# A change to a kernel

A Trainium2 kernel in raw Bass. Each change is traced through the code before it is run; then its result is given, and at the end why.

## The inputs

From the reference program:

~~~python
D_MODEL = 1024
BATCH = 1
SEQ = 256
DEPTH = 1
NSA_HEADS = 8
NSA_KV_GROUPS = 2
NSA_HPG = NSA_HEADS // NSA_KV_GROUPS
NSA_HEAD_DIM = 64
CMP_BLOCK = 32
CMP_STRIDE = 16
CMP_HIDDEN = 256
SLC_BLOCK = 64
SLC_COUNT = 16
WINDOW = 512
Q_BLOCK = 128
ROPE_THETA = 500000.0
ROPE_DIM = NSA_HEAD_DIM // 4
RET_HEADS = 4
RET_HEAD_DIM = 128
RET_CHUNK = 128
RET_ROT_BASE = 10000.0
MLP_HIDDEN = 4 * D_MODEL
NORM_EPS = 1e-6
NEG = -1e30
BIG = 1e30
NSA_Q_W = NSA_HEADS * NSA_HEAD_DIM
NSA_KV_W = NSA_KV_GROUPS * NSA_HEAD_DIM
RET_W = RET_HEADS * RET_HEAD_DIM
IN_SIZES = (NSA_Q_W, NSA_KV_W, NSA_KV_W, NSA_KV_W, NSA_KV_W, NSA_KV_W, NSA_KV_W, 3 * NSA_HEADS,
            RET_W, RET_W, RET_W, RET_W, D_MODEL, D_MODEL)
IN_WIDTH = sum(IN_SIZES)
MEM_LEN = 256
EPS = 1e-6
CHUNK = 64
SSD_D_INNER = D_MODEL
SSD_HEAD_DIM = 64
SSD_HEADS = SSD_D_INNER // SSD_HEAD_DIM
SSD_GROUPS = 2
SSD_STATE = 128
SSD_CONV = 4
SSD_CONV_CH = SSD_D_INNER + 2 * SSD_GROUPS * SSD_STATE
DT_MIN = 1e-3
def setup_inputs(seed=0):
    out = dict(first_inputs(seed))
    for name, value in second_inputs(seed + 1).items():
        if name != "x":
            out[name + "_2"] = value
    return out
def setup_inputs(seed=0):
    import zlib
    import numpy as np
    out = dict(_drawn_inputs(seed))
    spreads = {}
    factors = {'norm_mix': 2.808,
     'cmp_pos_k': 8.0,
     'cmp_pos_v': 2.811,
     'norm_mix_2': 2.838,
     'ssd_conv_b_2': 4.543,
     'ssd_norm_2': 5.445,
     'gla_b_a_2': 8.0,
     'gla_norm_2': 8.0,
     'norm_xattn_2': 8.0,
     'norm_mem_2': 8.0,
     'norm_ffn_2': 12.1,
     'norm_final_2': 8.011,
     'ssd_D_2': 8.0}
    for name, (base, spread) in spreads.items():
        noise = np.random.default_rng([zlib.crc32(name.encode()), seed]).standard_normal(out[name].shape)
        drawn = base * np.exp(spread * noise) if base else spread * noise
        out[name] = __import__('jax').numpy.asarray(drawn.astype(out[name].dtype))
    for name, factor in factors.items():
        out[name] = (out[name] * factor).astype(out[name].dtype)
    return out
~~~

## The kernel

This version passes the check below. Parts that the changes do not touch are left out, as marked.

~~~python
import math
from collections import deque, namedtuple
from contextlib import ExitStack
import numpy as np
import concourse.bass as bass
import concourse.mybir as mybir
F32 = mybir.dt.float32
F32R = mybir.dt.float32r
I32 = mybir.dt.int32
ALU = mybir.AluOpType
ACT = mybir.ActivationFunctionType
AX = mybir.AxisListType
P = 128
D = 1024
# ... lines 15 to 23 left out
            norm_ffn_2=8, conv_w=48, conv_b=12, gla_b=4, pe_k=16, pe_v=16)
ROWS = dict(norm_final=1024, norm_final_2=1024, ssd_dt_bias_2=16, ssd_A_log_2=16, ssd_D_2=16)
MIX, MLP, MIX2, MEM, XATTN, FFN = range(6)
SEMS = (
# ... lines 28 to 34 stand in the diff
    "pad", "conv_in", "conv", "silu", "gated", "Aexp", "dt", "soft_e", "soft_exp", "soft_sq", "soft", "a", "a_twice", "narrow", "sel", "cs_hi", "decays", "X", "Xd", "Xd_hi", "Xd_parts", "E",
    "y_sq", "y_sum", "y_rstd", "y_out", "yT_gain", "yT_hi", "yT", "la", "la_min", "la_ln", "bcum", "bexp", "qt", "kt",
    "klast", "khexp", "kh", "dec", "e2", "r", "o_sum", "o_rstd", "o_out", "oT2_hi", "oT2",
    "px_max", "px", "mk_hi", "mk_lo", "mv_hi", "qx_hi", "pxT_hi", "ox_hi", "last_row", "before", "last_sum", "out_act", "out_rows",
# ... lines 39 to 48 left out
    at, out = 0, {}
# ... lines 50 to 53 left out
def bc(v, axis, shape):
    return v.unsqueeze(axis).to_broadcast(shape)
# ... lines 56 to 61 left out
        self.tensor, self.at = tensor, at
# ... lines 63 to 66 left out
def build(nc, a, out):
    with ExitStack() as ctx:
        def sbuf(name, shape, dt=F32):
            return ctx.enter_context(nc.sbuf_tensor(name, shape, dt))
# ... lines 71 to 73 left out
        x, big = sbuf("x", [P, 2, D]), sbuf("big", [P, 2, D])
        w2k, w2v, wa2 = sbuf("w2k", [P, 2, 2, 64]), sbuf("w2v", [P, 2, 64]), sbuf("wa2", [80, 512])
        ident_, junk, half, ssq = sbuf("ident", [P, P]), sbuf("junk", [P, D]), sbuf("half", [P, 16]), sbuf("ssq", [P, 256])
        rows_rstd = sbuf("rows_rstd", [P, 256])
        final_col = sbuf("final_col", [P, 16])
# ... lines 79 to 82 left out
        psum = ctx.enter_context(nc.psum_tensor("ps", [P, 8, 512], F32))
        s = {n: ctx.enter_context(nc.semaphore("s_" + n)) for n in SEMS}
        landed = [ctx.enter_context(nc.semaphore(f"s_landed{i}")) for i in range(RAW)]
        taken = [ctx.enter_context(nc.semaphore(f"s_taken{b}")) for b in range(8)]
# ... lines 87 to 92 left out
        upper, after = const("upper"), const("after")
# ... lines 94 to 104 left out
        xT = pair(0, 8)
        norm_gain = {MIX: "norm_mix", MLP: "norm_mlp", MIX2: "norm_mix_2", MEM: "norm_mem_2",
                     XATTN: "norm_xattn_2", FFN: "norm_ffn_2"}
        sq_of = {MIX: 0, MLP: 1, MIX2: 2, MEM: 3, XATTN: 4, FFN: 5, "final": 6}
        sums = [[[stat(1) for _ in range(2)] for _ in range(2)] for _ in sq_of]
        rstd2 = [stat(2) for _ in sq_of]
        rstd = [[v[:, t:t + 1] for t in range(2)] for v in rstd2]
        zsums = [[stat(1) for _ in range(2)] for _ in range(2)]
        zsq, zboth, zrstd = ([stat(1) for _ in range(2)] for _ in range(3))
        mlp_rstd, x_scale, x_minus = stat(2), stat(2), stat(2)
        gain2 = final_col[:, 8:16]
# ... lines 116 to 222 left out
        tmpg = chunks(big[:, 0, :], 4)
# ... lines 224 to 232 left out
        pxT = [room_r[:, i:i + 2048].rearrange("p (h m n) -> p h m n", h=4, m=2) for i in (0, 2048)]
        oxT = pair(4096, 8)
        xm, xden = stat(8), stat(8)
# ... lines 236 to 243 stand in the diff
        def gives_back(i):
            return tiles[i - PARTS].release if i >= PARTS else 0
        def tensor(e):
            count, uses, fifo, seen = 0, [0] * 8, deque(range(8)), {}
            def need(sem, n):
                if seen.get(id(sem), 0) < n:
                    seen[id(sem)] = n
                    e.wait_ge(sem, n)
            def out_of(*names):
                for name in names:
                    need(taken[where[name].bank], where[name].use)
            def bank():
                b = fifo.popleft()
                uses[b] += 1
                if uses[b] > 1:
                    need(taken[b], uses[b] - 1)
# ... lines 260 to 273 left out
            def ends(inst, name, b):
                where[name] = Group(b, done(inst), uses[b])
# ... lines 276 to 331 left out
            def tm(name, w, c0, cn, hT, ready, ahead=False, first=0):
                K = w.shape[0] // P
# ... lines 334 to 370 left out
            def first_block(name, w):
                own, n = [bank(), bank()], 512
                def product(w_, k0, t, of, part, begins=False, ends_=False):
                    for k in range(k0, k0 + w_.k):
                        last = e.matmul(psum[:, own[t], :], xT[of][:, k, t * P:t * P + P], part[:, k - k0, :],
                                        start=begins and k == 0, stop=ends_ and k == 7)
# ... lines 377 to 395 stand in the diff
                    last = product(w1, 1, t, 0, w1.l)
# ... lines 397 to 406 stand in the diff
                need(s["lo"], w2.i + 1)
                for t in range(2):
                    last = product(w2, 2, t, 0, w2.l)
                w2.release = done(last)
                yield
                for k0 in (4, 6):
                    w_ = weight(w[k0 * P:(k0 + 2) * P, 0:n], 2, n)
                    need(s["hi"], w_.i + 1)
                    for t in range(2):
                        if k0 == 4:
                            need(s["xT_hi"], 3 + t)
# ... lines 418 to 422 left out
                    for t in range(2):
                        if k0 == 4:
                            need(s["xT"], 3 + t)
# ... lines 426 to 434 left out
            def narrow_in_strips():
                b = bank()
                need(s["narrow"], 32)
                out_of(*(("turn", MIX2, t, q) for t, q in BLOCKS))
                for k in range(8):
                    r = 32 * (k % 4)
                    last = e.matmul(psum[r:r + 32, b, 0:256], narrow[:, k, :], big[:, :, k * P:k * P + P],
# ... lines 442 to 463 left out
            def turn(name, ins):
                b = bank()
                need(s["ident"], 1)
                for i, v in enumerate(ins):
                    last = e.transpose(psum[0:v.shape[1], b, i * P:(i + 1) * P], v, ident)
                ends(last, name, b)
# ... lines 470 to 474 left out
            def spread_rstd(n, u):
                b = bank()
                need(s["spread"], n)
                for t in range(2):
                    last = e.transpose(psum[:, b, t * P:t * P + P], rows_rstd[:, t * P:t * P + P], ident)
                ends(last, ("spread", u), b)
# ... lines 481 to 502 left out
            def after_residual(u, name, first):
                units = lead(first, xT, x_ready(u))
# ... lines 505 to 510 left out
            def residual(u, name, gen):
                for n, _ in enumerate(gen):
# ... lines 513 to 518 left out
            def x_ready(u):
                return lambda k, t=1: need(s["xT"], 4 * u + (1 if k < 4 else 3) + t)
            def mixed_ready(u):
                return lambda k, t=1: need(s["mixT"], 4 * u + k // 2 + 1)
            def idle(n):
                zeros = junk[:, 0:P]
                for _ in range(n):
                    group(psum[:, fifo[0], 0:P], [(zeros, zeros)])
# ... lines 527 to 533 stand in the diff
            x_quarter(1)
            w_in = a["w_in"][0]
            units = first_block("qkv", w_in)
            next(units)
            for t in range(2):
                need(s[f"x{t}1"], 16)
                turn_x(MIX, t, 1)
            run(units)
            run(tm("qkv", w_in, 0, 1304, xT, x_ready(MIX), first=1))
            spread_rstd(2, MIX)
            fill = chain(*(tm(name, w_in, c0, 512, xT, x_ready(MIX), True)
                           for name, c0 in (("rq", 1304), ("rk", 1816), ("rg", 2840), ("rv", 2328))),
                         fm("sig", w_in, 3352, 2048, xT, x_ready(MIX)))
# ... lines 547 to 549 left out
            for t in range(2):
                turn(("qT", t), [two_heads(t, 2 * c) for c in range(4)])
# ... lines 552 to 569 left out
            turn("kT", [two_heads(t, at) for at in (KS, KW) for t in range(2)])
            need(s["again"], 1)
            for i, at in enumerate((KC, VC)):
                turn(("win", i), [two_heads(t, at + n) for n in range(2) for t in range(2)])
# ... lines 574 to 1025 left out
        def scalar(e):
# ... lines 1027 to 1033 left out
            def round_tile():
# ... lines 1035 to 1042 left out
                e.activation(t.h, t.raw, ACT.Copy).then_inc(s["hi"], 1)
# ... lines 1044 to 1062 left out
            def emptied(inst, name):
                inst.then_inc(taken[where[name].bank], 1)
            def out_of(name):
                e.wait_ge(taken[where[name].bank], where[name].use)
            def copy_out(dst, src, name, f=ACT.Copy, scale=None):
                full(name)
                emptied(e.activation(dst, src, f, scale=scaled(*scale) if scale else 1.0), name)
            nsum = 0
            def sum_of(v, t, q, u):
                nonlocal nsum
                if nsum >= 2:
                    e.wait_ge(s["sumsq"], nsum - 1)
                h = 512 * (nsum % 2)
                nsum += 1
                e.activation(junk[:, h:h + 512], v[:, t, 512 * q:512 * q + 512], ACT.Square, accum_out=sums[sq_of[u]][t][q],
                             scale=1 / 32).then_inc(s["sumsq"], 1)
            def rounds(u, q, eager=False, ts=(0, 1)):
                for t in ts:
                    name = ("turn", u, t, q)
# ... lines 1082 to 1084 left out
                    e.activation(dst_of[u][0][:, 4 * q:4 * q + 4, t * P:t * P + P],
                                 chunks(big[:, t, 512 * q:512 * q + 512], 4), ACT.Copy).then_inc(s["xT_hi"], 1)
            def mixed(u, sig):
                for q in range(4):
                    full((("second", u), q))
                    e.wait_ge(s["mix"], 4 * u + q + 1)
                    e.activation(mixT[u][0][:, 2 * q:2 * q + 2, :], sig[:, 8 + 2 * q:10 + 2 * q, :], ACT.Copy).then_inc(s["mix_hi"], 1)
            def residual(name, u):
                for q in range(2):
                    for t in range(2):
                        full((name, q, t))
                        if u == "final":
                            out_of((name, q, t))
                            sum_of(x, t, q, u)
                    if u != "final":
                        rounds(u, q, q == 1)
                        if q:
                            until(where["turn", u, 1, 1].at + 1)
# ... lines 1103 to 1111 left out
            for j in range(2):
                c = slice(256 * j, 256 * j + 256)
                e.dma_start(x[:, :, c], xin[:, :, c]).then_inc(s[f"x_quarter{j}"], 16)
            def scaled(u, t):
                if u == MIX2:
                    e.wait_ge(s["zrstd"], t + 1)
                    return zrstd[t]
# ... lines 1119 to 1126 stand in the diff
            quarter_rounded(1)
            round_tile()
            e.dma_start(cols[:, 8:], a["cols"][:, 8:]).then_inc(s["cols"], 16)
            round_tile()
            rounds(MIX, 1, True)
# ... lines 1132 to 1135 left out
            for q in range(2):
                sum_of(x, 0, q, MIX)
# ... lines 1138 to 1141 left out
            for q in range(2):
                sum_of(x, 1, q, MIX)
            def qkv_out(blk):
                for t in range(2):
# ... lines 1146 to 1154 left out
                    copy_out(o, v, ("qkv", blk, t), scale=(MIX, t))
            qkv_out(0)
            qkv_out(1)
            for i, (tab, red) in enumerate(((sin, tmp[2]), (cos, tmp[3]))):
# ... lines 1159 to 1161 left out
            def tm_out(dst, name, blocks, u, f=ACT.Copy):
                for blk in range(blocks):
                    for t in range(2):
# ... lines 1165 to 1167 left out
                        e.activation(dst[:, t, 512 * blk:512 * blk + 512], psum[:, g.bank, :], f,
                                     scale=scaled(u, t)).then_inc(taken[g.bank], 1)
            def projections():
                yield from tm_out(rq, "rq", 1, MIX)
                yield from tm_out(rk, "rk", 1, MIX)
                yield from tm_out(rg, "rg", 1, MIX, ACT.Silu)
                yield from tm_out(rv, "rv", 1, MIX)
# ... lines 1175 to 1194 left out
            e.activation(q_parts[0], qT, ACT.Copy).then_inc(s["qk_hi"], 1)
            out_of("kT")
            e.activation(k_parts[0], kT, ACT.Copy).then_inc(s["qk_hi"], 1)
# ... lines 1198 to 1219 left out
            def scores(p):
# ... lines 1221 to 1227 left out
                for g in range(2):
                    S = halves(psum[:, where["S", p, g].bank, 0:2 * nk])
                    for br in range(2):
                        n = 2 * g + br
                        inst = e.activation(probs_of(p)[:, g, br, :], S[:, br, :], ACT.Exp, bias=nmax[:, p, n:n + 1],
                                            scale=0.125, accum_out=psums[:, p, n:n + 1])
# ... lines 1234 to 1249 left out
            for p in range(8):
# ... lines 1251 to 1259 left out
                if p in (5, 7):
                    t = (p - 5) // 2
                    full(("retT", t))
                    e.activation(retT[0][:, :, t * P:t * P + P], chunks(psum[:, where["retT", t].bank, :], 4),
                                 ACT.Copy).then_inc(s["retT_hi"], 1)
                if p % 4 == 3:
                    t = p // 4
                    full(("O", t))
                    e.activation(nsaT[0][:, :, t * P:t * P + P], chunks(psum[:, where["O", t].bank, :], 4),
                                 ACT.Copy).then_inc(s["oT_hi"], 1)
# ... lines 1270 to 1277 left out
            def sums_rounded(u, q):
                if q in by_sums[u]:
                    n = nth_sums[u][q]
                    e.wait_ge(s["u_sums"], n + 1)
                    e.activation(us[n % 4][0], chunks(u_sums[n % 2], 4), ACT.Copy).then_inc(s["us_hi"], 1)
            def first_copied(u):
                full(("product", u, 1))
                e.activation(joined[:, 0, 256:512], psum[:, where["product", u, 1].bank, 256:512],
                             ACT.Copy).then_inc(s["first_product"], 1)
            def up(q):
# ... lines 1288 to 1299 left out
                e.activation(ups[q % 4][0], r, ACT.Copy).then_inc(s["up_hi"], 1)
# ... lines 1301 to 1306 left out
            for q in range(2):
                for t in range(2):
                    e.wait_ge(s["z"], 2 * q + t + 1)
                    c = slice(512 * q, 512 * q + 512)
                    e.activation(z_squares[:, t, c], z[:, t, c], ACT.Square, accum_out=zsums[t][q], scale=1 / 32).then_inc(s["zsq"], 1)
# ... lines 1312 to 1331 left out
            for t in range(2):
                e.wait_ge(s["zrstd"], t + 1)
                e.activation(x[:, t, :], z[:, t, :], ACT.Copy, scale=rstd[sq_of[MIX2]][t]).then_inc(s["y"], 1)
# ... lines 1335 to 1358 left out
            e.activation(cs, psum[:, where["cs"].bank, 0:256], ACT.Copy).then_inc(s["cs_hi"], 1)
# ... lines 1360 to 1362 left out
            def seg(q):
# ... lines 1364 to 1379 left out
                for t in range(2):
                    out_of(("seg", q, 1))
                    e.activation(E(t, q), E(t, q), ACT.Exp, scale=-1.0).then_inc(s["decays"], 1)
# ... lines 1383 to 1390 left out
            def y_out(t, g):
                full(("yT", t, g))
                e.wait_ge(s["yT_gain"], 2 * g + t + 1)
                e.activation(yT[0][:, 4 * g:4 * g + 4, t * P:t * P + P], chunks(xs[:, t, 512 * g:512 * g + 512], 4),
                             ACT.Copy).then_inc(s["yT_hi"], 1)
# ... lines 1396 to 1399 left out
            e.activation(CB_parts[0], CB[:, :, P:256], ACT.Copy).then_inc(s["Xd_hi"], 1)
            e.wait_ge(s["Xd"], 1)
            e.activation(Xd_parts[0], Xd, ACT.Copy).then_inc(s["Xd_hi"], 1)
# ... lines 1403 to 1418 left out
            e.activation(tmpg, bcum, ACT.Exp, scale=1 / 16).then_inc(s["bexp"], 1)
            e.activation(kt_, bcum, ACT.Exp, scale=-1 / 16).then_inc(s["bexp"], 1)
            until(where["la", 1].at + 5)
            e.wait_ge(s["klast"], 1)
            e.activation(kh, kh, ACT.Exp, scale=1 / 16).then_inc(s["khexp"], 1)
            e.activation(dec.unsqueeze(2), bcum.rearrange("p h (c n) -> p (h c) n", c=4)[:, :, 63:64], ACT.Exp,
                         scale=1 / 16).then_inc(s["dec"], 1)
# ... lines 1426 to 1432 left out
            def o_T(j):
# ... lines 1434 to 1436 left out
                e.activation(oT[0][:, c0:c0 + 4, t * P:t * P + P], chunks(gr[:, t, 512 * (j % 2):512 * (j % 2) + 512], 4),
                             ACT.Copy).then_inc(s["oT2_hi"], 1)
# ... lines 1439 to 1454 left out
            def projections3():
                for q in range(4):
# ... lines 1457 to 1459 left out
                    e.activation(mkT[0][:, 2 * q:2 * q + 2, :], mk[:, 2 * q:2 * q + 2, :], ACT.Copy).then_inc(s["mk_hi"], 1)
                for blk in range(2):
                    for t in range(2):
# ... lines 1463 to 1465 left out
                        e.activation(mv[0][:, t, 512 * blk:512 * blk + 512], psum[:, g.bank, :], ACT.Copy,
                                     scale=scaled(MEM, t)).then_inc(s["mv_hi"], 1)
            put_behind(projections3())
            for q in range(4):
                full(("qx", q))
                e.activation(qx[:, 2 * q:2 * q + 2, :], halves(psum[:, where["qx", q].bank, :]), ACT.Copy).then_inc(s["qx_hi"], 1)
            for h in range(4):
                full(("xS", h))
                e.wait_ge(s["px_max"], h + 1)
                for t in range(2):
                    inst = e.activation(px[:, t, h, :], psum[:, where["xS", h].bank, 256 * t:256 * t + 256], ACT.Exp,
                                        bias=xm[:, 2 * h + t:2 * h + t + 1], scale=x_scale[:, t:t + 1],
# ... lines 1478 to 1482 left out
            def px_T(h):
                full(("pxT", h))
                e.activation(pxT[0][:, h, :, :], halves(psum[:, where["pxT", h].bank, :]), ACT.Copy).then_inc(s["pxT_hi"], 1)
            px_T(0)
            px_T(1)
            for h in range(4):
# ... lines 1489 to 1491 left out
                e.activation(oxT[0][:, 2 * h:2 * h + 2, :], halves(psum[:, where["ox", h].bank, :]),
                             ACT.Copy).then_inc(s["ox_hi"], 1)
            residual("xo", FFN)
            until(where["spread", FFN].at)
            for q in range(11):
# ... lines 1497 to 1506 left out
                e.activation(ups[q % 4][0], tmps[q % 4], ACT.Copy).then_inc(s["up_hi"], 1)
# ... lines 1508 to 1511 left out
            for q, t in ((0, 0), (0, 1), (1, 0)):
                full((name, q, t))
                out_of((name, q, t))
                sum_of(x, t, q, "final")
            full((name, 1, 1))
            out_of((name, 1, 1))
            e.wait_ge(s["sumsq"], nsum - 1)
            e.activation(junk[:, 512:768], x[:, 1, 512:768], ACT.Square, accum_out=sums[sq_of["final"]][1][1],
                         scale=1 / 32).then_inc(s["sumsq"], 1)
# ... lines 1521 to 1536 stand in the diff
            lo, steps, behind, behind_at = 0, 0, iter(()), NEVER
            def step(inst):
                nonlocal steps
# ... lines 1540 to 1543 left out
            def rest_of_tile():
# ... lines 1545 to 1549 left out
                e.tensor_tensor(t.l, t.raw, t.h.bitcast(F32), ALU.subtract).then_inc(s["lo"], 1)
# ... lines 1551 to 1569 left out
            def emptied(inst, name):
                inst.then_inc(taken[where[name].bank], 1)
            def out_of(name):
                e.wait_ge(taken[where[name].bank], where[name].use)
            def bank_of(name):
                return psum[:, where[name].bank, :]
            def tt(o, i0, i1, op):
                return e.tensor_tensor(o, i0, i1, op)
            def ts(o, i, s1, op0, s2=None, op1=None):
                return e.tensor_scalar(o, i, s1, s2, op0) if op1 is None else e.tensor_scalar(o, i, s1, s2, op0, op1)
            def stt(o, i, sc, i1, op0, op1):
                return e.scalar_tensor_tensor(out=o, in0=i, scalar=sc, in1=i1, op0=op0, op1=op1)
            def rest(src, dst, hi_sem, n, done_sem):
                e.wait_ge(s[hi_sem], n)
                tt(dst[1], src, dst[0].bitcast(F32), ALU.subtract).then_inc(s[done_sem], 1)
# ... lines 1585 to 1598 left out
            def join(u, factor):
# ... lines 1600 to 1609 left out
                stt(x[:, 0, 0:512], joined[:, 0, :], factor[0], x[:, 0, 0:512], ALU.mult, ALU.add).then_inc(s["joined"], 1)
                settle()
                out_of(("product", u, 1))
                stt(x[:, 1, 0:512], joined[:, 1, :], factor[1], x[:, 1, 0:512], ALU.mult, ALU.add).then_inc(s["joined"], 1)
# ... lines 1614 to 1629 left out
            def residual(name, u, factor=None, factor_in=None, n=0):
                late = u == MIX2
                def add(q, t):
                    c = slice(512 * q, 512 * q + 512)
                    e.wait_ge(s["pe"], where[name, q, t].at)
                    if factor is None:
                        inst = tt(x[:, t, c], bank_of((name, q, t)), x[:, t, c], ALU.add)
                    else:
                        e.wait_ge(s[factor_in], n + t + 1)
                        inst = stt(x[:, t, c], bank_of((name, q, t)), factor[:, t:t + 1], x[:, t, c], ALU.mult, ALU.add)
                    emptied(inst, (name, q, t))
# ... lines 1641 to 1652 left out
                for t in range(2):
                    if not late:
                        until(where["tail", u].at if u != "final" else where[name, 1, t].at)
# ... lines 1656 to 1660 left out
                if u == MIX2:
                    e.wait_ge(s["rows"], 80)
                    for q in range(2):
                        for t in range(2):
                            c = slice(512 * q, 512 * q + 512)
                            tt(z[:, t, c], x[:, t, c], row("norm_final")[:, c], ALU.mult).then_inc(s["z"], 1)
            def spread(u):
                name = ("spread", u)
                full(name)
                emptied(e.tensor_copy(rows_rstd[:, :], bank_of(name)[:, 0:256]), name)
# ... lines 1671 to 1679 left out
            def gated(u, sig):
                for q in range(4):
# ... lines 1682 to 1686 left out
                    emptied(tt(g, halves(bank_of(name)), g, ALU.mult), name)
            def mixed(u, sig):
                until(where[("first", u), 3].at + 1)
                for q in range(4):
                    g, f, name = sig[:, 8 + 2 * q:10 + 2 * q, :], sig[:, 2 * q:2 * q + 2, :], (("second", u), q)
                    full(name)
                    e.wait_ge(s["gates"], 8 * u + q + 5)
                    emptied(tt(g, halves(bank_of(name)), g, ALU.mult), name)
                    out_of(name)
                    tt(g, g, f, ALU.add).then_inc(s["mix"], 1)
# ... lines 1697 to 1713 stand in the diff
            rests(MIX, 1)
            C1 = 6.28125
            C2 = float(np.float32(np.round((2 * math.pi - C1) * 2.0 ** 18) / 2.0 ** 18))
# ... lines 1717 to 1724 left out
            for t in range(2):
                step(ts(ang[:, t, :], const("inv"), posf[:, t:t + 1], ALU.mult))
            for i, quarter in enumerate((0.0, 0.25)):
                turns, red = (tmp[n][:, 0:144].rearrange("p (t f) -> p t f", t=2) for n in (i, 2 + i))
                settle()
                step(ts(turns, ang, 1 / (2 * math.pi), ALU.mult, quarter, ALU.add))
                settle()
                step(ts(turns, turns, MAGIC, ALU.add))
                settle()
                step(ts(turns, turns, MAGIC, ALU.subtract))
                settle()
                step(stt(red, turns, -C1, ang, ALU.mult, ALU.add))
                settle()
                step(stt(red, turns, -C2, red, ALU.mult, ALU.add))
                settle()
                step(stt(red, turns, -C3, red, ALU.mult, ALU.add))
                if quarter:
                    settle()
                    step(ts(red, red, math.pi / 2, ALU.add))
                settle()
                ts(red, red, TOP, ALU.min, -TOP, ALU.max).then_inc(s["red"], 1)
                until(where["qkv", 0, 1].at + 2)
            rotated = {"q_rot": 0, "r_rot": 0}
            def rotate(o1, o2, i1, i2, c, sn, shape, sem, tmp=tmp):
                n = int(np.prod(shape[1:]))
                names = " ".join("abc"[:len(shape) - 1])
                v = [y[:, 0:n].rearrange(f"p ({names}) -> p {names}", **dict(zip("abc", shape[1:]))) for y in tmp]
                if rotated[sem]:
                    e.wait_ge(s[sem], rotated[sem])
                rotated[sem] += 2
# ... lines 1755 to 1759 left out
                tt(o1, v[0], v[1], ALU.subtract).then_inc(s[sem], 1)
                tt(o2, v[2], v[3], ALU.add).then_inc(s[sem], 1)
# ... lines 1762 to 1793 left out
            for i, pe_col in enumerate(("pe_k", "pe_v")):
# ... lines 1795 to 1798 left out
                tt(win_b[i][:, 0:480].rearrange("p (j g c) -> p j g c", j=16, g=2), src,
                   col(pe_col).unsqueeze(2).unsqueeze(3).to_broadcast([P, 16, 2, 15]), ALU.add).then_inc(s["windows"], 1)
# ... lines 1801 to 1822 left out
            tt(pc2, pc2, bc(mxc, 2, [P, 16, 15]), ALU.subtract).then_inc(s["pc_sub"], 1)
# ... lines 1824 to 1826 left out
            def scores(p):
# ... lines 1828 to 1839 left out
                ts(mx, mx, -0.125, ALU.mult).then_inc(s["nmax"], 1)
# ... lines 1841 to 1849 left out
            tt(pc2, pc2, cf.to_broadcast([P, 16, 15]), ALU.mult).then_inc(s["pc"], 1)
# ... lines 1851 to 1915 left out
            e.wait_ge(s["gain2"], 1)
            e.wait_ge(s["mlp_rstd"], 2)
# ... lines 1918 to 1951 left out
            stt(e_, dt_, -1.0, dt_, ALU.mult, ALU.min).then_inc(s["soft_e"], 1)
# ... lines 1953 to 1973 left out
            stt(a3, dt3, -1.0, bc(Aexp, 1, [P, 2, 16]), ALU.mult, ALU.mult).then_inc(s["a"], 1)
# ... lines 1975 to 2032 left out
            def y_scaled(t, g):
                y, n = xs[:, t, 512 * g:512 * g + 512], 2 * g + t
                e.wait_ge(s["y_rstd"], n + 1)
                ts(y, y, yrs[:, n:n + 1], ALU.mult).then_inc(s["y_out"], 1)
            def y_T(t, g):
# ... lines 2038 to 2044 left out
                tt(l_, v, h_.bitcast(F32), ALU.subtract).then_inc(s["yT"], 1)
# ... lines 2046 to 2085 left out
            stt(tmpg, la, -1.0, la, ALU.mult, ALU.min).then_inc(s["la_min"], 1)
# ... lines 2087 to 2096 left out
            stt(gq, gq, P ** -0.5, tmpg, ALU.mult, ALU.mult).then_inc(s["qt"], 1)
# ... lines 2098 to 2101 left out
            tt(by_chunk(kh), by_chunk(bcum)[:, :, 63:64].to_broadcast([P, 16, 64]), by_chunk(bcum),
               ALU.subtract).then_inc(s["klast"], 1)
# ... lines 2104 to 2109 left out
            tt(ke[:, :, 0:64], kh[:, :, 0:64], dec3[:, :, 1:2].to_broadcast([P, 4, 64]), ALU.mult).then_inc(s["e2"], 1)
            e.tensor_copy(ke[:, :, 64:P], kh[:, :, 64:P]).then_inc(s["e2"], 1)
            e.wait_ge(s["qt"], 1)
            tt(qe[:, :, 64:P], gq[:, :, 192:256], dec3[:, :, 2:3].to_broadcast([P, 4, 64]), ALU.mult).then_inc(s["e2"], 1)
# ... lines 2114 to 2117 left out
            def o_T(j):
# ... lines 2119 to 2121 left out
                gain = col("gla_norm_2").unsqueeze(1).unsqueeze(3).to_broadcast([P, 2, 2, P])
# ... lines 2123 to 2145 left out
            def projections3():
# ... lines 2147 to 2153 left out
                for blk in range(2):
                    for t in range(2):
# ... lines 2156 to 2158 left out
                        e.wait_ge(s["rstd"], 2 * nth_rstd[MEM] + t + 1)
                        stt(mv[1][:, t, c], psum[:, g.bank, :], rstd[sq_of[MEM]][t], mv[0][:, t, c].bitcast(F32),
                            ALU.mult, ALU.subtract).then_inc(taken[g.bank], 1)
# ... lines 2162 to 2168 left out
            for h in range(4):
                full(("xS", h))
                mx = xm[:, 2 * h:2 * h + 2]
                step(e.tensor_reduce(mx, halves(bank_of(("xS", h))), AX.X, ALU.max))
                settle()
                e.wait_ge(s["x_scale"], 2)
# ... lines 2175 to 2180 left out
            def px_T(h):
                until(where["pxT", h].at)
                e.wait_ge(s["pxT_hi"], h + 1)
                emptied(tt(pxT[1][:, h, :, :], halves(bank_of(("pxT", h))), pxT[0][:, h, :, :].bitcast(F32), ALU.subtract),
# ... lines 2185 to 2187 left out
            for h in range(4):
# ... lines 2189 to 2193 left out
                emptied(tt(l_, halves(bank_of(("ox", h))), h_.bitcast(F32), ALU.subtract), ("ox", h))
            residual("xo", FFN)
            spread(FFN)
            for q in range(11):
# ... lines 2198 to 2202 left out
                emptied(tt(r, halves(bank_of(name)), rows_of(2), ALU.mult), name)
# ... lines 2204 to 2206 left out
                emptied(tt(r, halves(bank_of(name)), r, ALU.mult), name)
                rest(r, ups[q % 4], "up_hi", 16 + q + 1, "upT")
                if q in (1, 2):
                    sums_rest(1, q - 1)
            name, gain = ("down", 1), row("norm_final_2")
            e.wait_ge(s["rstd"], 2 * nth_rstd[FFN] + 2)
            def add(q, t):
                full((name, q, t))
                c = slice(512 * q, 512 * q + 512)
                return stt(x[:, t, c], bank_of((name, q, t)), rstd[sq_of[FFN]][t], x[:, t, c], ALU.mult, ALU.add)
# ... lines 2217 to 2227 stand in the diff
            out_of((name, 1, 1))
            tt(big[:, 1, 512:768], part, gain[:, 512:768], ALU.mult).then_inc(s["last_row"], 1)
            full("last")
            emptied(stt(rest_, bank_of("last")[:, 0:256], rstd[sq_of[FFN]][1], rest_, ALU.mult, ALU.add), "last")
            out_of("last")
            e.wait_ge(s["before"], 1)
            e.tensor_tensor_reduce(junk[:, 768:D], rest_, rest_, 1 / D, last_sums[2], ALU.mult, ALU.add, sum_D).then_inc(s["last_sum"], 1)
# ... lines 2235 to 2241 stand in the diff
            steps = 0
            def step(inst):
                nonlocal steps
# ... lines 2245 to 2248 left out
            def rsqrt(o, sem):
                settle()
                e.tensor_tensor(o, o, half[:, 0:o.shape[-1]], ALU.pow).then_inc(s[sem], 1)
            def normed(after_, order):
                for t in range(2):
                    s0, s1 = sums[sq_of[after_]][t]
                    e.wait_ge(s["sumsq"], 4 * sq_of[after_] + order[t])
                    step(e.tensor_scalar(rstd[sq_of[after_]][t], s0, s1, EPS, ALU.add, ALU.add))
                    rsqrt(rstd[sq_of[after_]][t], "rstd")
            def spread(u, r, after):
                if after:
                    e.wait_ge(taken[where[after].bank], where[after].use)
                for t in range(2):
                    e.tensor_copy(rows_rstd[:, t * P:t * P + P], r[t].to_broadcast([P, P])).then_inc(s["spread"], 1)
            def up_sums_of(u, q):
# ... lines 2264 to 2267 left out
                step(e.tensor_tensor(o[:, 0:2, :], v[:, 0:4:3, :], bc(v[:, 1, :], 1, [P, 2, P]), ALU.subtract))
# ... lines 2269 to 2271 left out
                e.tensor_tensor(o[:, 3, :], v[:, 2, :], o[:, 2, :], ALU.subtract).then_inc(s["u_sums"], 1)
# ... lines 2273 to 2279 left out
            def rsqrt_mean(o, ss, n, sem):
                step(e.tensor_scalar(o, ss, 1.0 / n, EPS, ALU.mult, ALU.add))
                rsqrt(o, sem)
# ... lines 2283 to 2286 left out
            normed(MIX, (2, 4))
            e.wait_ge(s["rstd"], 2)
            spread(MIX, rstd[sq_of[MIX]], None)
# ... lines 2290 to 2292 left out
            e.dma_start(final_col[:, 0:8], a["norm_final"].rearrange("(c p) -> p c", p=P),
                        allow_slow_non_contiguous=True).then_inc(s["final_col"], 16)
# ... lines 2295 to 2300 left out
            e.wait_ge(s["final_col"], 16)
            e.wait_ge(s["cols"], 16)
            e.tensor_tensor(gain2, final_col[:, 0:8], col("norm_mix_2"), ALU.mult).then_inc(s["gain2"], 1)
# ... lines 2304 to 2310 left out
            for t in range(2):
                r = rstd[sq_of[MLP]][t]
                e.wait_ge(s["rstd"], 2 * nth_rstd[MLP] + t + 1)
                e.tensor_tensor(mlp_rstd[:, t:t + 1], r, r, ALU.mult).then_inc(s["mlp_rstd"], 1)
            all_up_sums(0)
            e.wait_ge(s["xT"], 4 * MIX2 + 4)
# ... lines 2317 to 2320 left out
            for t in range(2):
                s0, s1 = sums[sq_of[MIX2]][t]
                r, sq, both, rr = rstd[sq_of[MIX2]][t], zsq[t], zboth[t], zrstd[t]
                e.wait_ge(s["sumsq"], 4 * sq_of[MIX2] + 3 + t)
# ... lines 2325 to 2329 left out
                e.wait_ge(s["zsq"], 3 + t)
# ... lines 2331 to 2336 left out
                e.tensor_tensor(rr, rr, r, ALU.mult).then_inc(s["zrstd"], 1)
            e.wait_ge(s["zrstd"], 2)
# ... lines 2339 to 2357 left out
            e.wait_ge(s["rstd"], 2 * nth_rstd[MEM] + 2)
            spread(MEM, rstd[sq_of[MEM]], ("sig2", 7))
            normed(XATTN, (3, 4))
            e.wait_ge(s["rstd"], 2 * nth_rstd[XATTN] + 2)
            for v, f in ((x_scale, 1 / 16), (x_minus, -1 / 16)):
                e.tensor_scalar(v, rstd2[sq_of[XATTN]], f, None, ALU.mult).then_inc(s["x_scale"], 1)
            normed(FFN, (3, 4))
            e.wait_ge(s["rstd"], 2 * nth_rstd[FFN] + 2)
            spread(FFN, rstd[sq_of[FFN]], ("mk", 3))
            all_up_sums(1)
            of, n = sums[sq_of["final"]], 4 * sq_of["final"]
            before_0, before_1, before_D = last_sums
            e.wait_ge(s["sumsq"], n + 2)
# ... lines 2371 to 2373 left out
            e.wait_ge(s["sumsq"], n + 3)
            r = rstd[sq_of["final"]][0]
            step(e.tensor_tensor(r, of[0][1], before_0, ALU.add))
            settle()
            e.tensor_tensor(r, r, half[:, 0:1], ALU.pow).then_inc(s["rstd"], 1)
            e.wait_ge(s["sumsq"], n + 4)
            e.tensor_tensor(before_D, of[1][1], before_1, ALU.add).then_inc(s["before"], 1)
            e.wait_ge(s["last_sum"], 1)
            e.tensor_tensor(rstd[sq_of["final"]][1], sum_D, half[:, 0:1], ALU.pow).then_inc(s["rstd"], 1)
        block.gpsimd(gpsimd)
        def sync(e):
            xin = a["x"].rearrange("b (t p) d -> p (b t) d", p=P)
            e.dma_start(cols[:, 0:8], a["cols"][:, 0:8]).then_inc(s["gain"], 16)
            w1_behind = {7: 0, 9: 1, 11: 2, 12: 3, 17: 4, 18: 5, 19: 6, 21: 7}
            for t in loaded:
# ... lines 2389 to 2396 left out
                        e.dma_start(x[:, half_, 512:], xin[:, half_, 512:]).then_inc(s[f"x{half_}1"], 16)
                n = w1_behind.get(t.i)
                if n is not None:
                    name, to, w1 = ("w1k", w1k, a["cmp_k_w1"][0]) if n < 4 else ("w1v", w1v, a["cmp_v_w1"][0])
# ... lines 2401 to 2410 stand in the diff
    v = {}
    v["upper"] = i[:, None] <= i[None, :]
    v["after"] = i[:, None] > i[None, :]
    v["causal"] = np.where(i[None, :] <= i[:, None], 0.0, NEG)
# ... lines 2415 to 2465 left out
~~~

## The check

Each version is built for the chip and then run in the instruction-level simulator with its race detector on. The run must end, and the outputs must be finite and agree with the reference within bounds. A version can fail by a data race, a semaphore race, a deadlock, NaN or inf, wrong values, a read of memory that it has not written, or a refusal by the build. The simulator fills memory that was never written with NaN and refuses most reads of bytes that still belong to an earlier tile.

## Change 1, to the kernel above

~~~diff
--- before.py
+++ after.py
@@ -28,7 +28,7 @@
     "x_quarter0", "x_quarter1", "x01", "x11", "gain", "ident", "consts", "decay", "cols", "rows", "pos", "w1k", "w1v", "w2k", "w2v", "wa2", "mem", "out",
     "pe", "hi", "lo",
     "act_step", "dve_step", "pool_step",
-    "final_col", "gain2", "sumsq", "zsq", "rstd", "z", "zrstd", "mlp_rstd", "x_scale", "spread", "xT_hi", "xT", "y",
+    "final_col", "gain2", "sumsq", "zsq", "rstd", "z", "zrstd", "mlp_rstd", "x_scale", "spread", "xT_hi", "xT", "x_even_hi", "x_even", "y",
     "zeros", "red", "trig", "q_rot", "r_rot", "gsig", "again", "no_keys", "win_end", "windows", "pc_sub", "pc_exp", "pc", "nmax", "weighed",
     "ret_sq", "ret_rstd", "ret", "oT_hi", "retT_hi", "gates", "mix", "mix_hi", "mixT", "up", "up_hi", "upT",
     "qk_hi", "qk", "w_sums", "u_sums", "us_hi", "usT", "first_product", "joined",
@@ -236,8 +236,6 @@
         mixT = [pair(8192, 8), pair(12288, 8)]
         gain_of = {u: gain2 if u == MIX2 else col(norm_gain[u]) for u in norm_gain}
         dst_of = {MIX: xT, MLP: xT, MIX2: xT, MEM: memT, XATTN: xT, FFN: xT}
-        x_gained = [big[:, :, 256 * j:256 * j + 256].rearrange("p t (c n) -> p c t n", c=2) for j in range(2)]
-        xT_quarter = [[v[:, 2 * j:2 * j + 2, :].rearrange("p c (t n) -> p c t n", t=2) for v in xT] for j in range(2)]
         BLOCKS = [(t, q) for q in range(2) for t in range(2)]
         where, needed = {}, {}
         tiles, loaded, made = [], [], []
@@ -377,19 +375,22 @@
                     return last
                 w0, w1 = (weight(w[k * P:k * P + P, 0:n], 1, n) for k in range(2))
                 need(s["hi"], w0.i + 1)
-                need(s["xT_hi"], 1)
+                need(s["x_even_hi"], 1)
                 for t in range(2):
                     product(w0, 0, t, 0, w0.h, True)
                 need(s["lo"], w0.i + 1)
                 for t in range(2):
                     product(w0, 0, t, 0, w0.l)
-                need(s["xT"], 1)
+                need(s["x_even"], 1)
                 for t in range(2):
                     last = product(w0, 0, t, 1, w0.h)
                 w0.release = done(last)
                 need(s["hi"], w1.i + 1)
+                need(s["xT_hi"], 1)
                 for t in range(2):
                     product(w1, 1, t, 0, w1.h)
+                need(s["xT"], 1)
+                for t in range(2):
                     product(w1, 1, t, 1, w1.h)
                 need(s["lo"], w1.i + 1)
                 for t in range(2):
@@ -397,10 +398,12 @@
                 w1.release = done(last)
                 w2 = weight(w[2 * P:4 * P, 0:n], 2, n)
                 need(s["hi"], w2.i + 1)
+                need(s["x_even_hi"], 2)
                 need(s["xT_hi"], 2)
                 for t in range(2):
                     product(w2, 2, t, 0, w2.h)
                 yield
+                need(s["x_even"], 2)
                 need(s["xT"], 2)
                 for t in range(2):
                     product(w2, 2, t, 1, w2.h)
@@ -527,7 +530,9 @@
             need(s["zeros"], 1)
             def x_quarter(j):
                 need(s[f"x_quarter{j}"], 16)
-                turn(("quarter", j), [x[:, t, 256 * j + P * c:256 * j + P * c + P] for c in range(2) for t in range(2)])
+                for k in (2 * j, 2 * j + 1):
+                    turn(("chunk", k), [x[:, t, P * k:P * k + P] for t in range(2)])
+                    uses[where["chunk", k].bank] -= 1
             idle(6)
             x_quarter(0)
             idle(2)
@@ -1119,8 +1124,11 @@
                 e.wait_ge(s["rstd"], 2 * nth_rstd[u] + t + 1)
                 return rstd[sq_of[u]][t]
             def quarter_rounded(j):
-                out_of(("quarter", j))
-                e.activation(xT_quarter[j][0], x_gained[j], ACT.Copy).then_inc(s["xT_hi"], 1)
+                e.wait_ge(s["gain"], 16)
+                for k, sem in ((2 * j, "x_even_hi"), (2 * j + 1, "xT_hi")):
+                    e.wait_ge(s["pe"], where["chunk", k].at)
+                    e.activation(xT[0][:, k, :], psum[:, where["chunk", k].bank, 0:256], ACT.Copy,
+                                 scale=gain_of[MIX][:, k:k + 1]).then_inc(s[sem], 1)
             round_tile()
             quarter_rounded(0)
             round_tile()
@@ -1521,16 +1529,14 @@
             e.wait_ge(s["rstd"], 2 * nth_rstd["final"] + 1)
             e.wait_ge(s["last_row"], 2)
             e.activation(x[:, 0, 0:512], big[:, 0, 0:512], ACT.Copy, scale=rstd[sq_of["final"]][0]).then_inc(s["out_act"], 1)
-            o = out.rearrange("b (t p) d -> p (b t) d", p=P)
-            e.wait_ge(s["out_act"], 1)
-            e.dma_start(o[:, 0, 0:512], x[:, 0, 0:512]).then_inc(s["out"], 16)
             e.wait_ge(s["last_row"], 3)
             e.activation(x[:, 0, 512:D], big[:, 0, 512:D], ACT.Copy, scale=rstd[sq_of["final"]][0]).then_inc(s["out_act"], 1)
             full("last")
             e.wait_ge(s["rstd"], 2 * nth_rstd["final"] + 2)
-            e.activation(x[:, 1, 0:512], big[:, 1, 0:512], ACT.Copy, scale=rstd[sq_of["final"]][1]).then_inc(s["out_act"], 1)
+            e.activation(x[:, 1, 0:384], big[:, 1, 0:384], ACT.Copy, scale=rstd[sq_of["final"]][1]).then_inc(s["out_act"], 1)
+            o = out.rearrange("b (t p) d -> p (b t) d", p=P)
             e.wait_ge(s["out_act"], 3)
-            e.dma_start(o[:, 1, 0:512], x[:, 1, 0:512]).then_inc(s["out"], 16)
+            e.dma_start(o[:, 1, 0:384], x[:, 1, 0:384]).then_inc(s["out"], 16)
             assert hi == len(tiles)
         block.scalar(scalar)
         def vector(e):
@@ -1697,17 +1703,15 @@
                     rest(g, [v[:, 2 * q:2 * q + 2, :] for v in mixT[u]], "mix_hi", 4 * u + q + 1, "mixT")
             e.memset(junk[:, 0:P], 0.0).then_inc(s["zeros"], 1)
             e.wait_ge(s["gain"], 16)
-            def quarter_gained(j):
-                name, shape = ("quarter", j), [P, 2, 2, P]
-                e.wait_ge(s["pe"], where[name].at)
-                emptied(tt(x_gained[j], bank_of(name).rearrange("p (c t n) -> p c t n", c=2, t=2),
-                           gain_of[MIX][:, 2 * j:2 * j + 2].unsqueeze(2).unsqueeze(3).to_broadcast(shape), ALU.mult), name)
-            quarter_gained(0)
+            def quarter_rest(j):
+                for k, hi_sem, sem in ((2 * j, "x_even_hi", "x_even"), (2 * j + 1, "xT_hi", "xT")):
+                    e.wait_ge(s[hi_sem], j + 1)
+                    stt(xT[1][:, k, :], bank_of(("chunk", k))[:, 0:256], gain_of[MIX][:, k:k + 1],
+                               xT[0][:, k, :].bitcast(F32), ALU.mult, ALU.subtract).then_inc(s[sem], 1)
             rest_of_tile()
-            rest(x_gained[0], xT_quarter[0], "xT_hi", 1, "xT")
-            quarter_gained(1)
+            quarter_rest(0)
             rest_of_tile()
-            rest(x_gained[1], xT_quarter[1], "xT_hi", 2, "xT")
+            quarter_rest(1)
             rest_of_tile()
             gains(MIX, 1, True)
             rest_of_tile()
@@ -2217,11 +2221,11 @@
             join(1, rstd[sq_of[FFN]])
             for t in range(2):
                 emptied(add(0, t), (name, 0, t))
+            emptied(add(1, 0), (name, 1, 0))
             for t in range(2):
                 out_of((name, 0, t))
                 tt(big[:, t, 0:512], x[:, t, 0:512], gain[:, 0:512], ALU.mult).then_inc(s["last_row"], 1)
-            for t in range(2):
-                emptied(add(1, t), (name, 1, t))
+            emptied(add(1, 1), (name, 1, 1))
             part, rest_ = x[:, 1, 512:768], x[:, 1, 768:D]
             out_of((name, 1, 0))
             tt(big[:, 0, 512:D], x[:, 0, 512:D], gain[:, 512:D], ALU.mult).then_inc(s["last_row"], 1)
@@ -2235,7 +2239,8 @@
             tt(big[:, 1, 768:D], rest_, gain[:, 768:D], ALU.mult).then_inc(s["last_row"], 1)
             e.wait_ge(s["rstd"], 2 * nth_rstd["final"] + 2)
             e.wait_ge(s["last_row"], 5)
-            ts(x[:, 1, 512:D], big[:, 1, 512:D], rstd[sq_of["final"]][1], ALU.mult).then_inc(s["out_rows"], 1)
+            for c in (slice(384, 640), slice(640, D)):
+                ts(x[:, 1, c], big[:, 1, c], rstd[sq_of["final"]][1], ALU.mult).then_inc(s["out_rows"], 1)
             assert lo == len(tiles)
         block.vector(vector)
         def gpsimd(e):
@@ -2401,10 +2406,11 @@
                     j = 4 * (n % 4)
                     e.dma_start(to[:, j:j + 4, :], w1[j * P:(j + 4) * P, :].rearrange("(k p) n -> p k n", p=P)).then_inc(s[name], 16)
             o = out.rearrange("b (t p) d -> p (b t) d", p=P)
-            for t, (name, n) in enumerate((("out_act", 2), ("out_rows", 1))):
+            for t, c, name, n in ((0, slice(0, 512), "out_act", 1), (0, slice(512, D), "out_act", 2),
+                                  (1, slice(384, 640), "out_rows", 1), (1, slice(640, D), "out_rows", 2)):
                 e.wait_ge(s[name], n)
-                e.dma_start(o[:, t, 512:D], x[:, t, 512:D]).then_inc(s["out"], 16)
-            e.wait_ge(s["out"], 64)
+                e.dma_start(o[:, t, c], x[:, t, c]).then_inc(s["out"], 16)
+            e.wait_ge(s["out"], 80)
         block.sync(sync)
 def shape_constants():
     i = np.arange(P)
~~~

### Trace

1. The diff, hunk by hunk.
- SEMS: adds `x_even_hi` and `x_even`.
- Views: removes `x_gained` (in `big`) and `xT_quarter`.
- `first_block`: chunk 0 waits on `x_even_hi`/`x_even` 1, chunk 1 on `xT_hi`/`xT` 1, chunks 2-3 on both pairs at 2.
- `x_quarter`: two `turn(("chunk", k))` per quarter, one PSUM bank each, columns 0:256, followed by `uses[...] -= 1`.
- `quarter_rounded` (ScalarE): reads the chunk bank, scale `gain_of[MIX][:, k:k+1]`, writes `xT[0][:, k, :]`, increments `x_even_hi` or `xT_hi`.
- Scalar tail: drops the DMA of `o[:, 0, 0:512]`; tile 1 narrows to 0:384.
- `quarter_rest` (VectorE): reads the chunk bank, writes `xT[1][:, k, :]`, increments `x_even` or `xT`; `quarter_gained` and its `emptied` go.
- Vector tail: `add(1, 0)` moves ahead of the two `last_row` products.
- Vector tail: final `ts` splits into 384:640 and 640:1024, two `out_rows` increments.
- Sync tail: four output DMAs, final wait `out` 80.

2. Counts of `xT_hi` and `xT`. Before: one increment per quarter, so 2 before `rounds(MIX, 1, True)`. After: only k=1 and k=3 increment them, again 2. `need(s["xT_hi"], 3 + t)` and `x_ready`'s `4 * u + ...` keep their meaning. `x_even_hi` and `x_even` reach 2 (k=0, k=2), matching the waits at 1 and 2.

3. Writers and readers of `xT` chunks 0-3. ScalarE waits `gain` 16 and `pe >= where["chunk", k].at`, then writes `xT[0][:, k, :]`, shape [128, 256], matching `psum[..., 0:256]` with t=0 at 0:128 and t=1 at 128:256. VectorE waits `hi_sem >= j + 1`, so it reads the bank and `xT[0]` only after ScalarE's activation on that bank completed: no ScalarE/VectorE collision in one bank. The `stt` has one PSUM tensor input, one SBUF tensor input and a pointer scalar; the Trainium skill, "PSUM — Partial Sum Buffer", allows one PSUM tensor input. TensorE reads chunk 0 hi after `x_even_hi` 1, lo after `x_even` 1; chunk 1 after `xT_hi`/`xT` 1; chunks 2-3 after both at 2. Later users wait `x_ready(MIX)`, and TensorE has already waited on all four counts in `first_block`. Each `xT` byte is written before it is read.

4. Bank order. Lines 260-273 and part of 528-533 are left out; the printed `bank()` pops from `fifo` and `idle` writes `fifo[0]` without popping. By the printed calls: chunk 0 takes bank 0, chunk 1 bank 1, `idle(2)` writes bank 2, chunk 2 takes bank 2, chunk 3 bank 3, `own` takes 4 and 5, the two `turn_x(MIX, t, 1)` take 6 and 7. The `idle` matmuls and chunk 2's transposes are both TensorE writes, which land in program order.

5. Reuse of chunk banks, counts. After `uses[b] -= 1`, `uses[0..3]` is 0. The next `bank()` returning 0 sets it to 1, `uses[b] > 1` is false, and no `taken` wait is emitted. Nothing increments `taken` for chunks, so the next use's `emptied` brings `taken[b]` to 1, matching `use` 1. The counts stay consistent, and no deadlock arises from them.

6. Reuse of chunk banks, order. The removed block carried the only `taken` guard. Question: can TensorE overwrite banks 0-3 while VectorE still reads them? All eight banks are popped once before any returns to the front, so bank 0 is next taken at the earliest after the two `turn_x` calls, in `run(units)` or `run(tm("qkv", ..., first=1))`. By then TensorE has executed `need(s["x_even"], 2)` and `need(s["xT"], 2)`, which stand directly after the first `yield` and so run at the start of `run(units)`. Those increments are attached to the four `stt` instructions that are the last readers of banks 0-3, and ScalarE's reads precede them through `hi_sem`. `first_block` after the yield writes only `own`. If `turn_x` takes one bank each, it stays in 6 and 7; its body is left out, and `turn` as printed takes one. The two `need` lines close the suspicion.

7. Deadlock at the start. ScalarE: `round_tile`, `quarter_rounded(0)`, `round_tile`, `quarter_rounded(1)`; these need only `pe` counts from transposes, issued before `first_block`. VectorE: `rest_of_tile` (needs `hi` 1), `quarter_rest(0)`, `rest_of_tile`, `quarter_rest(1)`. TensorE needs `lo` 1, `x_even` 1, `hi` 2, `xT` 1, `lo` 2, all produced without TensorE progress past the transposes. `x_even` 2 needs only ScalarE's quarter 1. No cycle appears. The `pe` count gains two increments, but waits use `where[...].at` or a tile's recorded `release`.

8. Reordered adds in the vector tail. Order now: add(0,0), add(0,1), add(1,0), two products, add(1,1). Products read `x[:, t, 0:512]` after `out_of((name, 0, t))`. add(1,0) writes `x[:, 0, 512:D]`, disjoint from them, after `full((name, 1, 0))`; the third product still waits `out_of((name, 1, 0))`. `last_row` increments keep their order 1 to 5. Nothing printed makes TensorE's group (1,0) wait on `last_row`.

9. New VectorE write `x[:, 1, 384:640]`. Earlier ScalarE readers of these bytes: `sum_of(x, 1, 0, "final")` reads 0:512 and the Square reads 512:768. The write waits `rstd >= 2 * nth_rstd["final"] + 2`. That increment follows GpSimd's `last_sum` wait, which follows VectorE's reduce after `before` 1, which follows `sumsq >= n + 4`. That count includes both ScalarE reads, completed in order on one engine. VectorE's own product reading `x[:, 1, 0:512]` is `last_row` 2, covered by `wait_ge(last_row, 5)`, which also orders the writes of `big[:, 1, 384:1024]` before their read. ScalarE now writes only 0:384, so the two engines' ranges are disjoint.

10. Output DMAs. Sync: `x[:, 0, 0:512]` after `out_act` 1, `x[:, 0, 512:D]` after 2, `x[:, 1, 384:640]` after `out_rows` 1, `x[:, 1, 640:D]` after 2. Scalar: `x[:, 1, 0:384]` after `out_act` 3. Each of these semaphores has one incrementing engine. Tile 1 coverage is 384 + 256 + 384 = 1024; tile 0 is 512 + 512. Five DMAs at 16 give 80, and the single wait is at the full 80. The second `ts` writes 640:1024 while the DMA of 384:640 may run, on disjoint bytes.

11. Resources. Two added semaphores; about 130 names are printed, against the 256 on the core, of which some are reserved. No SBUF is added. ScalarE no longer reads `big[:, :, 0:512]` early. The hi part is `gain * psum` rounded on write and the lo part is the same product minus hi, as before to fp32 rounding.

12. Weighing. No step reached a fault. The riskiest new access is TensorE's rewrite of banks 0-3 with no `taken` wait; `need(s["x_even"], 2)` and `need(s["xT"], 2)` after the first `yield` order it behind the last readers. The forecast is a pass.

Verdict before the run: it passes the check (chance of passing: 80 in 100).

### Result

The version passed the check. It also gave the right result on a Trainium2 chip.

## Why change 1 passed

A near version failed with a data race:

~~~text
PsumBankConflict: PSUM bank conflict (core 0): DVE READ(ps) and the earlier Activation READ(ps) both use PSUM bank 0, partitions 0-31, and nothing orders them: the earlier instruction is Activation instruction #5 and engine DVE is only synchronized with Activation instructions through #4.
Prior Instruction I-7776 : ACT Activation out=[dt.float32r@room_r_set+256:[[28100, 128], [1, 256]]] in=[dt.float32@ps_set+256:[[4096, 128], [1, 256]], 0, dt.float32@cols_set+1:[[154, 128], [1, 1]], 0] func=ActivationFunctionType.Copy  update:S[s_xT_hi]++1
[cut]
~~~

From that version to this one:

~~~diff
--- before.py
+++ after.py
@@ -531,6 +531,7 @@
             def x_quarter(j):
                 need(s[f"x_quarter{j}"], 16)
-                turn(("quarter", j), [x[:, t, 256 * j + P * c:256 * j + P * c + P] for c in range(2) for t in range(2)])
-                uses[where["quarter", j].bank] -= 1
+                for k in (2 * j, 2 * j + 1):
+                    turn(("chunk", k), [x[:, t, P * k:P * k + P] for t in range(2)])
+                    uses[where["chunk", k].bank] -= 1
             idle(6)
             x_quarter(0)
@@ -1124,10 +1125,8 @@
                 return rstd[sq_of[u]][t]
             def quarter_rounded(j):
-                name = ("quarter", j)
                 e.wait_ge(s["gain"], 16)
-                e.wait_ge(s["pe"], where[name].at)
-                for c, sem in ((0, "x_even_hi"), (1, "xT_hi")):
-                    k = 2 * j + c
-                    e.activation(xT[0][:, k, :], psum[:, where[name].bank, 256 * c:256 * c + 256], ACT.Copy,
+                for k, sem in ((2 * j, "x_even_hi"), (2 * j + 1, "xT_hi")):
+                    e.wait_ge(s["pe"], where["chunk", k].at)
+                    e.activation(xT[0][:, k, :], psum[:, where["chunk", k].bank, 0:256], ACT.Copy,
                                  scale=gain_of[MIX][:, k:k + 1]).then_inc(s[sem], 1)
             round_tile()
@@ -1706,9 +1705,7 @@
             e.wait_ge(s["gain"], 16)
             def quarter_rest(j):
-                name = ("quarter", j)
-                for c, hi_sem, sem in ((0, "x_even_hi", "x_even"), (1, "xT_hi", "xT")):
-                    k = 2 * j + c
+                for k, hi_sem, sem in ((2 * j, "x_even_hi", "x_even"), (2 * j + 1, "xT_hi", "xT")):
                     e.wait_ge(s[hi_sem], j + 1)
-                    stt(xT[1][:, k, :], bank_of(name)[:, 256 * c:256 * c + 256], gain_of[MIX][:, k:k + 1],
+                    stt(xT[1][:, k, :], bank_of(("chunk", k))[:, 0:256], gain_of[MIX][:, k:k + 1],
                                xT[0][:, k, :].bitcast(F32), ALU.mult, ALU.subtract).then_inc(s[sem], 1)
             rest_of_tile()
~~~

The weakest place was the pair of PSUM readers the change adds: ScalarE in `quarter_rounded` and VectorE in `quarter_rest`. The Trainium skill, "PSUM — Partial Sum Buffer", states the rule: two engines on one bank and quadrant at once collide, read against read included, even at disjoint columns. `for k in (2 * j, 2 * j + 1): turn(("chunk", k), ...)` gives each chunk its own bank, with one ScalarE read and one VectorE read. `e.wait_ge(s[hi_sem], j + 1)` waits for the increment on that very ScalarE read, so each bank's readers are ordered.

The near version put both chunks of a quarter in one bank, at `256 * c`. VectorE's read for `c = 0` waited only for `x_even_hi`, while ScalarE's second activation still read columns 256:512. The message names that activation: I-7776, `ps_set+256`, updating `s_xT_hi`, instruction #5, with VectorE synchronized only through #4. The later access is likely the `c = 0` `stt`. Message and skill page agree. The near version on a chip: not run.

The `hi_sem` wait stands in both versions; it suffices only with one bank per chunk. The earlier kernel had VectorE alone read the quarter bank. Reuse without a `taken` wait is ordered by `need(s["x_even"], 2)` and `need(s["xT"], 2)`, provided no chunk bank comes round before them, which rests on left-out lines.

The trace in hindsight. Step 3 decided it: `hi_sem` puts VectorE behind ScalarE's read of that chunk's bank; step 6 argued bank reuse.

Step 6 goes beyond the printed code in "All eight banks are popped once before any returns to the front" and "at the earliest after the two `turn_x` calls". The hunk context shows `idle(6)`, `x_quarter(0)`, `idle(2)`; four chunks, two `own` and two `turn_x` calls make eight only if `turn_x` pops one bank each and banks return at the back, both left out. The claim is unsupported, not shown false. Steps 4 and 11 (bank numbers, semaphore total) also rested on left-out lines. Step 4 is false in "part of 528-533": the hunk that starts at line 527 prints all of those lines. Step 7 is too narrow in its two uses of "only": `quarter_rounded` also waits for `gain`, and `x_even` is incremented by VectorE after its own `rest_of_tile`; neither comes from TensorE, so its conclusion stands. The passing race check settles bank reuse in the simulator, and the build settles the semaphore count.

To carry over. When a change makes ScalarE and VectorE both read transposed data from PSUM, VectorE after ScalarE, list for each bank every read by each engine and check that VectorE's wait covers ScalarE's last read of that bank, not just of the same columns.
